# A change to a kernel

A Trainium2 kernel in Tile. Each change is traced through the code before it is run; then its result is given, and at the end why.

## The inputs

From the reference program:

~~~python
D_MODEL = 1024
BATCH = 1
SEQ = 256
DEPTH = 2
GRID_W = 64
CTX_LEN = 256
Q_BLOCK = 128
ROPE_THETA = 10000.0
EPS = 1e-6
SSM_EXPAND = 2
SSM_D_INNER = SSM_EXPAND * D_MODEL
SSM_HEAD_DIM = 64
SSM_HEADS = SSM_D_INNER // SSM_HEAD_DIM
SSM_GROUPS = 4
SSM_STATE = 128
SSM_CONV = 5
SSM_CHUNK = 128
SSM_BC = SSM_GROUPS * SSM_STATE
SSM_CONV_DIM = SSM_D_INNER + 2 * SSM_BC
GQA_HEAD_DIM = 128
GQA_HEADS = D_MODEL // GQA_HEAD_DIM
GQA_KV_HEADS = 2
GQA_GROUP = GQA_HEADS // GQA_KV_HEADS
GQA_WIDTH = GQA_HEADS * GQA_HEAD_DIM
GQA_KV_WIDTH = GQA_KV_HEADS * GQA_HEAD_DIM
DIFF_HEAD_DIM = 64
DIFF_HEADS = D_MODEL // (2 * DIFF_HEAD_DIM)
DIFF_QK_WIDTH = DIFF_HEADS * 2 * DIFF_HEAD_DIM
DIFF_V_WIDTH = DIFF_HEADS * 2 * DIFF_HEAD_DIM
N_BRANCHES = 3
FFN_HIDDEN = int(math.ceil(8 * D_MODEL / 3 / 256)) * 256
DEEPNORM_ALPHA = (2 * DEPTH) ** 0.25
DEEPNORM_BETA = (8 * DEPTH) ** -0.25
IN_WIDTH = sum(IN_SIZES)
IN_OFFSETS = tuple(int(o) for o in np.cumsum(IN_SIZES)[:-1])
~~~

The reference program's inputs, by name, type and shape:

~~~text
x: float32 [1, 256, 1024]
c: float32 [1, 1024]
ctx: float32 [1, 256, 1024]
c_ctx: float32 [1024]
ada_w: float32 [2, 1024, 6144]
ada_b: float32 [2, 6144]
w_in: float32 [2, 1024, 12864]
b_gate: float32 [2, 3072]
ssm_conv_w: float32 [2, 5, 3072]
ssm_conv_b: float32 [2, 3072]
ssm_dt_bias: float32 [2, 2, 32]
ssm_a_log: float32 [2, 2, 32]
ssm_d: float32 [2, 32]
ssm_norm_w: float32 [2, 2048]
w_ssm_out: float32 [2, 2048, 1024]
gqa_q_norm: float32 [2, 128]
gqa_k_norm: float32 [2, 128]
w_gqa_out: float32 [2, 1024, 1024]
diff_lambda: float32 [2, 4, 64]
diff_norm_w: float32 [2, 128]
w_diff_out: float32 [2, 1024, 1024]
w_o: float32 [2, 1024, 1024]
ln1_g: float32 [2, 1024]
ln1_b: float32 [2, 1024]
ffn_w_in: float32 [2, 1024, 5632]
ffn_w_out: float32 [2, 2816, 1024]
ln2_g: float32 [2, 1024]
ln2_b: float32 [2, 1024]
~~~

## The kernel

This version passes the check below. Parts that the changes do not touch are left out, as marked.

~~~python
import heapq
import math
import numpy as np
import concourse.bass as bass
import concourse.tile as tile
from concourse import mybir
F32 = mybir.dt.float32
F32R = mybir.dt.float32r
AF = mybir.ActivationFunctionType
ALU = mybir.AluOpType
AX = mybir.AxisListType
PSUM = bass.MemoryType.PSUM
DRAM = bass.MemoryType.DRAM
D = 1024
NT = 512
NL = 256
DEPTH = 2
KT = D // 128
GRID_W = 64
ROPE_THETA = 10000.0
EPS = 1e-6
HID = 2816
ALPHA = (2 * DEPTH) ** 0.25
O_Z, O_XS, O_B, O_C, O_DT = 0, 2048, 4096, 4608, 5120
O_GQ, O_GK, O_GV = 5184, 6208, 6464
O_DQ, O_DK, O_DV, O_GATE = 6720, 7744, 8768, 9792
C_ADAB, C_BG, C_CB, C_NW, C_G1, C_B1 = 0, 48, 72, 96, 112, 120
C_CW, C_G2, C_B2, C_DW, C_QN, C_KN, C_D = 128, 248, 256, 264, 265, 266, 267
NPAR = 283
NCONST = 6 * 128 + 4 * 256 + 2
SIZES = {"cst": 1, "w4": 10, "s2": 64, "s1": 18, "sh": 8, "misc": 4, "tiny": 40, "ps": 8}
SLOT = {"cst": NCONST, "w4": 1024, "s2": 512, "s1": 256, "sh": 128, "misc": 288, "tiny": 32, "ps": 512}
def host_constants():
    def tables(head_dim):
        d_axis = head_dim // 2
        inv = ROPE_THETA ** (-np.arange(0, d_axis, 2, dtype=np.float32) / np.float32(d_axis))
        inv = inv.astype(np.float32)
        t = np.arange(NL)
        r = (t // GRID_W).astype(np.float32)[:, None] * inv
        c = (t % GRID_W).astype(np.float32)[:, None] * inv
        ang = np.concatenate([r, r, c, c], axis=-1)
        reps = 128 // head_dim
        return (np.tile(np.cos(ang).T, (reps, 1)).astype(np.float32),
                np.tile(np.sin(ang).T, (reps, 1)).astype(np.float32))
    def rotation(head_dim):
        q = head_dim // 4
        m = np.zeros((128, 128), np.float32)
        for b in range(0, 128, 2 * q):
            for i in range(q):
                m[b + q + i, b + i] = -1.0
                m[b + i, b + q + i] = 1.0
        return m
    cg, sg = tables(128)
    cd, sd = tables(64)
    up = np.triu(np.ones((128, 128), np.float32))
    sel = np.zeros((128, 2), np.float32)
    for g in range(4):
        for r in range(2):
            sel[32 * g + r, r] = 1.0
    parts = [np.eye(128, dtype=np.float32), up, np.ascontiguousarray(up.T), np.ones((128, 128), np.float32),
             rotation(128), rotation(64), cg, sg, cd, sd, sel]
    return np.ascontiguousarray(np.concatenate(parts, axis=1))
class View:
    __slots__ = ("buf", "ops", "shape", "box", "dims")
    def __init__(self, buf, ops, shape, box, dims):
        self.buf, self.ops, self.shape, self.box, self.dims = buf, ops, tuple(shape), box, dims
    def _with(self, op, shape, dims=None):
        return View(self.buf, self.ops + (op,), shape, self.box, dims)
# ... lines 69 to 71 left out
        shape, dims, box = [], [], list(self.box)
# ... lines 73 to 87 left out
    def rearrange(self, pattern, **sizes):
        lhs, rhs = pattern.split("->")
        def parse(t):
            out, group = [], None
            for w in t.replace("(", " ( ").replace(")", " ) ").split():
                if w == "(":
                    group = []
                elif w == ")":
                    out.append(group)
                    group = None
                elif group is not None:
                    group.append(w)
                else:
                    out.append([w])
            return out
        size = dict(sizes)
        for names, d in zip(parse(lhs), self.shape):
            known = math.prod(size[n] for n in names if n in size)
            for n in names:
                if n not in size:
                    size[n] = d // known
        return self._with(("rearrange", pattern, sizes), [math.prod(size[n] for n in g) for g in parse(rhs)])
    def unsqueeze(self, d):
        s = list(self.shape)
        s.insert(d, 1)
        return self._with(("unsqueeze", d), s)
    def to_broadcast(self, shape):
        return self._with(("to_broadcast", shape), shape)
    def bitcast(self, dt):
        return self._with(("bitcast", dt), self.shape, self.dims)
    def real(self):
        ap = self.buf.ap
        for op in self.ops:
            if op[0] == "idx":
                ap = ap[op[1]]
            elif op[0] == "rearrange":
                ap = ap.rearrange(op[1], **op[2])
            else:
                ap = getattr(ap, op[0])(op[1])
        return ap
# ... lines 128 to 130 left out
    def __init__(self, cls, shape, dt, tag, cap):
        self.cls, self.shape, self.dt, self.tag, self.cap = cls, shape, dt, tag, cap
        self.first = self.last = None
        self.left, self.held, self.ap = 0, False, None
        self.writes, self.reads, self.groups = [], [], []
def _overlap(a, b):
    return all(x0 < y1 and y0 < x1 for (x0, x1), (y0, y1) in zip(a, b))
def _covers(a, b):
    return all(x0 <= y0 and y1 <= x1 for (x0, x1), (y0, y1) in zip(a, b))
class Op:
    __slots__ = ("eng", "fn", "args", "kw", "dur", "preds", "succs", "bufs", "need", "ready", "start", "end", "nbytes",
                 "prio", "chain")
class Plan:
    def __init__(self, sizes):
        self.sizes = sizes
        self.ops, self.bufs = [], []
        self.shift = 0
        self.vector, self.scalar = _Eng(self, "DVE", "vector"), _Eng(self, "Act", "scalar")
        self.tensor, self.gpsimd = _Eng(self, "PE", "tensor"), _Eng(self, "Pool", "gpsimd")
        self.sync = _Eng(self, "SP", "sync")
    def tile(self, cls, shape, dt, tag=None, cap=None):
        b = Buf(cls, list(shape), dt, tag, cap)
        b.seq = len(self.bufs)
        self.bufs.append(b)
        return View(b, (), shape, tuple((0, s) for s in shape), list(range(len(shape))))
    @staticmethod
    def free(v):
        return math.prod(v.shape[1:])
    def cost(self, eng, fn, out, ins, kw):
        n = self.free(out) if isinstance(out, View) else 0
        src = ins[0] if ins else None
        sp = lambda v: isinstance(v, View) and v.buf.cls == "ps"
        if eng == "PE":
            if fn == "transpose":
                return 20 + src.shape[0] * 0.68
            rhs, m = ins[1], ins[0].shape[-1]
            n = self.free(rhs)
            if rhs.buf.dt == F32R:
                return n / 2.4 + 2 if n >= 256 else 4 * n / 2.4
            c = 4 * n / 2.4 + 4
            return c * 0.28 if m <= 32 else c * 0.6 if m <= 64 else max(c, 20)
        if eng == "DVE":
            if fn == "reciprocal":
                return 60 + 6.4 * n
            if fn == "tensor_reduce":
                return 70 + 1.04 * self.free(src)
            if fn in ("tensor_scalar", "tensor_copy", "memset"):
                slow = sp(out) or sp(src)
                return 65 + (1.04 if slow else 0.52) * n
            return 70 + 1.04 * n
        if eng == "Act":
            ptr = sum(isinstance(kw.get(k), View) for k in ("bias", "scale"))
            if fn == "mul":
                ptr = sum(isinstance(v, View) for v in ins[1:])
            return 0.833 * n + (51 if sp(src) else 92) + 93 * ptr
        return 70 + 2.1 * n
    def record(self, eng, fn, args, kw):
        op = Op()
        op.eng, op.fn, op.args, op.kw = eng, fn, args, kw
        outs, ins = [], []
        rest = list(args)
        if "out" in kw:
            outs.append(kw["out"])
        else:
            outs.append(rest.pop(0))
        if "accum_out" in kw:
            outs.append(kw["accum_out"])
        ins = rest + [v for k, v in kw.items() if k not in ("out", "accum_out")]
        k = len(self.ops)
        op.nbytes = 0
        if fn == "dma_start":
            v = kw["out"] if isinstance(kw["out"], View) else kw["in_"]
            op.nbytes = 4 * math.prod(v.shape)
            op.dur = 60
        else:
            op.dur = self.cost(eng, fn, outs[0], [v for v in ins if isinstance(v, View)], kw)
        preds, bufs = set(), []
        for v in ins:
            if isinstance(v, View):
                b = v.buf
                preds.update(j for x, j in b.writes if _overlap(x, v.box))
                b.reads.append((v.box, k))
                bufs.append(b)
        for v in outs:
            if isinstance(v, View):
                b = v.buf
                preds.update(j for x, j in b.writes if _overlap(x, v.box))
                preds.update(j for x, j in b.reads if _overlap(x, v.box))
                b.writes = [w for w in b.writes if not _covers(v.box, w[0])] + [(v.box, k)]
                b.reads = [w for w in b.reads if not _covers(v.box, w[0])]
                bufs.append(b)
        if eng == "PE" and kw.get("start", True):
            v = outs[0]
            a, z = v.box[0]
            preds.update(j for x, y, j in v.buf.groups if x < z and a < y)
            v.buf.groups = [w for w in v.buf.groups if not (a <= w[0] and w[1] <= z)]
        if eng == "PE" and kw.get("stop", True):
            outs[0].buf.groups.append((*outs[0].box[0], k))
        preds.discard(k)
        op.preds = preds
        op.bufs = list(dict.fromkeys(bufs))
        for b in op.bufs:
            if b.first is None:
                b.first = k
            b.last = k
            b.left += 1
        op.prio = k + self.shift
        self.ops.append(op)
    def schedule(self):
# ... lines 240 to 265 left out
        free = {e: 0.0 for e in engines}
# ... lines 267 to 275 left out
        def allowed(b):
            if used[b.cls] >= self.sizes[b.cls]:
                return False
            if b.cap:
                key = (b.cls, b.tag)
                if count.get(key, 0) >= b.cap or fifo[key][-1] is not b:
                    return False
            if b.first > cur:
                seg = load[b.cls][cur:b.first]
                if seg.size and seg.max() + 1 > self.sizes[b.cls]:
                    return False
            return True
        def take(b):
            b.held = True
            used[b.cls] += 1
            load[b.cls][0:b.first] += 1
            if b.cap:
                key = (b.cls, b.tag)
                count[key] = count.get(key, 0) + 1
                fifo[key].pop()
        def drop(b):
            used[b.cls] -= 1
            load[b.cls][0:b.last + 1] -= 1
            if b.cap:
                count[(b.cls, b.tag)] -= 1
        left = n
        while left:
            while wait and wait[0][0] <= t:
                k = heapq.heappop(wait)[1]
                heapq.heappush(ready[ops[k].eng], (ops[k].prio, k))
# ... lines 306 to 375 left out
    def emit(self, nc, order, make_tile):
        def real(v):
            if isinstance(v, View):
                if v.buf.ap is None:
                    v.buf.ap = make_tile(v.buf)
                return v.real()
            return v
        attr = {"PE": nc.tensor, "DVE": nc.vector, "Act": nc.scalar, "Pool": nc.gpsimd, "SP": nc.sync}
        for k in order:
            op = self.ops[k]
            getattr(attr[op.eng], op.fn)(*[real(v) for v in op.args], **{a: real(v) for a, v in op.kw.items()})
class _Eng:
    def __init__(self, plan, eng, name):
        self._plan, self._eng = plan, eng
    def __getattr__(self, fn):
        return lambda *args, **kw: self._plan.record(self._eng, fn, args, kw)
def trunk(tc, x, c, cx, c_ctx, ada_w, ada_b, w_in, b_gate, conv_w, conv_b, dt_bias, a_log, ssm_d, norm_w,
# ... lines 393 to 395 left out
    V, A, T, G, S = plan.vector, plan.scalar, plan.tensor, plan.gpsimd, plan.sync
    def t2(n=512, dt=F32, tag=None, cap=None):
        return plan.tile("s2", [128, n], dt, tag, cap)
    def t1(n=256, dt=F32, tag=None, cap=None):
        return plan.tile("s1", [128, n], dt, tag, cap)
    def th(n=128, tag=None, cap=None):
        return plan.tile("sh", [128, n], F32, tag, cap)
    def tiny(n, p=128):
        return plan.tile("tiny", [p, n], F32)
    def psum(tag=None, cap=None):
        return plan.tile("ps", [128, 512], F32, tag, cap)
    def psd():
        return psum("d", 4)
    def dram(shape):
        return plan.tile("dram", shape, F32)
    cst = plan.tile("cst", [128, NCONST], F32)
    S.dma_start(out=cst, in_=consts)
    ident, up, lo, ones, rotg, rotd = [cst[:, i * 128:(i + 1) * 128] for i in range(6)]
# ... lines 414 to 417 left out
    def transpose(o, i):
        T.transpose(o, i, ident[:i.shape[0], :i.shape[0]])
    def load_raw(src, kt, cols):
        raw = plan.tile("w4", [128, kt, cols], F32, "raw", 4)
        S.dma_start(out=raw, in_=src.rearrange("(k p) c -> p k c", p=128))
        return raw
    def load_w(src, kt, cols):
        raw = load_raw(src, kt, cols)
        wh = plan.tile("w4", [128, kt, cols], F32R, "wh", 4)
        wl = plan.tile("w4", [128, kt, cols], F32R, "wl", 4)
        A.copy(wh, raw)
        V.tensor_sub(wl, raw, wh.bitcast(F32))
        return wh, wl
    def dense(ps, w, kn, xs, first=True, last=True, c0=0, cols=128):
        wh, wl = w
        s = slice(c0, c0 + cols)
        for k in range(kn):
            xh, xl = xs(k)
            T.matmul(ps, wh[:, k, s], xh, start=first and k == 0, stop=False)
            T.matmul(ps, wh[:, k, s], xl, start=False, stop=False)
            T.matmul(ps, wl[:, k, s], xh, start=False, stop=last and k == kn - 1)
    def split(h, l, src):
        A.copy(h, src)
        V.tensor_sub(l, src, h.bitcast(F32))
    def sigmoid(o, src, bias=0.0):
        A.activation(o, src, AF.Exp, scale=-1.0, bias=bias)
        A.activation(o, o, AF.Ln, bias=1.0)
        A.activation(o, o, AF.Exp, scale=-1.0)
    def rsqrt(o, src, n):
        A.activation(o, src, AF.Ln, bias=eps, scale=1.0 / n)
        A.activation(o, o, AF.Exp, scale=-0.5)
    def mm3(ps, ah, al, bh, bl, start, stop):
        T.matmul(ps, ah, bh, start=start, stop=False)
        T.matmul(ps, ah, bl, start=False, stop=False)
        T.matmul(ps, al, bh, start=False, stop=stop)
# ... lines 453 to 457 left out
        ps = psum()
# ... lines 459 to 468 left out
    def load_params(i):
        rows = [th(), th(), th()]
        r2 = lambda a: a.rearrange("(k p) -> k p", p=128)
        for o, n, src in ((C_ADAB, 48, r2(ada_b[i])), (C_BG, 24, r2(b_gate[i])), (C_CB, 24, r2(conv_b[i])),
                          (C_NW, 16, r2(norm_w[i])), (C_G1, 8, r2(ln1_g[i])), (C_B1, 8, r2(ln1_b[i]))):
# ... lines 474 to 484 left out
        ps = psum()
# ... lines 486 to 489 left out
        p = plan.tile("misc", [128, NPAR], F32)
# ... lines 491 to 515 left out
    def make_ada(i, cc):
        if i not in ada:
            ada[i] = plan.tile("misc", [128, 48, 2], F32)
        ps = psum("ada", 1)
# ... lines 520 to 532 left out
        bias = par[i][:, C_ADAB + b0:C_ADAB + b0 + 4].unsqueeze(2).to_broadcast([128, 4, 2])
        V.tensor_tensor(ada[i][:, b0:b0 + 4, :], psT[:, 0:8].rearrange("p (b r) -> p b r", r=2), bias, ALU.add)
    def mod_cols(i, m, gb):
        t = plan.tile("tiny", [128, 2, 2, KT], F32)
# ... lines 537 to 548 left out
    def alpha_cols(i, g0, b0):
        t = plan.tile("tiny", [128, 2, KT], F32)
        V.tensor_scalar(t[:, 0, :], par[i][:, g0:g0 + 8], ALPHA, None, ALU.mult)
        V.tensor_scalar(t[:, 1, :], par[i][:, b0:b0 + 8], ALPHA, None, ALU.mult)
        return t
    scT = cond_vectors()
    load_params(0)
    for cc in range(4):
# ... lines 557 to 559 left out
    xT = [(t2(NT, F32R), t2(NT, F32R)) for _ in range(KT)]
    for t in range(4):
        r = 1 if t < 2 else 0
        src = (cx if t < 2 else x)[0, (t % 2) * 128:(t % 2) * 128 + 128, :]
        ts_ = slice(t * 128, (t + 1) * 128)
# ... lines 565 to 580 left out
    for i in range(DEPTH):
        need_ctx = i < DEPTH - 1
        T0 = 0 if need_ctx else NL
        TN = NT - T0
        P, W = par[i], w_in[i]
# ... lines 586 to 589 left out
        def xcols(a, b):
            return lambda k: (xT[k][0][:, a:b], xT[k][1][:, a:b])
        def proj(col, a, cols=128, halves=False):
            w = load_w(W[:, col:col + cols], KT, cols)
            ps = psd()
            if halves and a == 0:
                dense(ps[0:cols, 0:256], w, KT, xcols(0, 256), cols=cols)
                dense(ps[0:cols, 256:512], w, KT, xcols(256, 512), cols=cols)
            else:
                dense(ps[0:cols, 0:NT - a], w, KT, xcols(a, NT), cols=cols)
            return ps
        h8 = lambda a: a.rearrange("p (h d) -> p h d", d=64)
        h4 = lambda a: a.rearrange("p (h t) -> p h t", t=128)
        fl = lambda a: a.rearrange("p c h -> p (c h)")
        tok = lambda: plan.tile("s1", [128, 4, 64], F32)
        adt_tok, dt_tok, f_tok, nf_tok, wdec, etot = [tok() for _ in range(6)]
        def do_dt():
            ps = proj(O_DT, 0, cols=64, halves=True)
            xx, e, z, pl = [t2()[0:64] for _ in range(4)]
            V.tensor_scalar(xx, ps[0:64], nega[i][:, 1:2], None, ALU.add)
            A.activation(e, xx, AF.Abs)
            A.activation(e, e, AF.Exp, scale=-1.0)
            V.tensor_scalar(xx, xx, 0.0, None, ALU.max)
            V.tensor_scalar(z, e, 2.0, None, ALU.add)
            V.reciprocal(z, z)
            V.tensor_tensor(z, z, e, ALU.mult)
            V.tensor_tensor(e, z, z, ALU.mult)
            V.tensor_scalar(pl, e, 1.0 / 17, None, ALU.mult)
            for k in (15, 13, 11, 9, 7, 5, 3):
                V.scalar_tensor_tensor(pl, pl, 1.0 / k, e, ALU.add, ALU.mult)
            V.scalar_tensor_tensor(pl, pl, 1.0, z, ALU.add, ALU.mult)
            V.scalar_tensor_tensor(xx, pl, 2.0, xx, ALU.mult, ALU.add)
            V.tensor_scalar(pl, xx, nega[i][:, 0:1], -1.0, ALU.mult, ALU.mult)
            ps2 = psum()
            for cc in range(4):
                transpose(ps2[:, cc * 64:cc * 64 + 64], pl[:, cc * 128:(cc + 1) * 128])
                transpose(ps2[:, 256 + cc * 64:320 + cc * 64], xx[:, cc * 128:(cc + 1) * 128])
            V.tensor_copy(fl(adt_tok), ps2[:, 0:256])
            A.copy(fl(dt_tok), ps2[:, 256:512])
            ps3 = psum()
            for cc in range(4):
                s = slice(cc * 128, (cc + 1) * 128)
                T.matmul(ps3[0:32, s], adt_tok[:, cc, 0:32], up, start=True, stop=True)
                T.matmul(ps3[32:64, s], adt_tok[:, cc, 32:64], lo, start=True, stop=True, tile_position=(0, 32))
            fT = t2()[0:64]
            V.tensor_copy(fT, ps3[0:64])
            G.dma_start(out=f_d, in_=fT)
            ps4 = psum()
            for cc in range(4):
                transpose(ps4[:, cc * 64:cc * 64 + 64], fT[:, cc * 128:(cc + 1) * 128])
            T.matmul(ps4[:, 256:512], ones, fl(adt_tok), start=True, stop=True)
            V.tensor_copy(fl(f_tok), ps4[:, 0:256])
            V.tensor_scalar(nf_tok, f_tok, -1.0, None, ALU.mult)
            A.activation(fl(etot), ps4[:, 256:512], AF.Exp)
            V.tensor_tensor(fl(wdec), ps4[:, 256:512], fl(f_tok), ALU.subtract)
            A.activation(fl(wdec), fl(wdec), AF.Exp)
            V.tensor_tensor(fl(wdec), fl(wdec), fl(dt_tok), ALU.mult)
        def conv(col, j, dst, a, halves=False):
            n = NT - a
            ps = proj(col, a, halves=halves)
            p3 = ps[:, 0:n].rearrange("p (s t) -> p s t", t=256)
            acc = t2(n)
            a3 = acc.rearrange("p (s t) -> p s t", t=256)
            wc = lambda k: P[:, C_CW + k * 24 + j:C_CW + k * 24 + j + 1]
            A.activation(acc, ps[:, 0:n], AF.Identity, scale=wc(2), bias=P[:, C_CB + j:C_CB + j + 1])
            for k in (0, 1, 3, 4):
                o = k - 2
                lo_, hi_ = max(0, -o), 256 - max(0, o)
                V.scalar_tensor_tensor(a3[:, :, lo_:hi_], p3[:, :, lo_ + o:hi_ + o], wc(k), a3[:, :, lo_:hi_],
                                       ALU.mult, ALU.add)
            sg = t2(n)
            sigmoid(sg, acc)
            V.tensor_tensor(dst[:, a:NT], sg, acc, ALU.mult)
        def ssm_steps():
            do_dt()
            yield
            for g in range(4):
                Bg, Cg = t2(), t2()
                conv(O_B + g * 128, 16 + g, Bg, 0, halves=(g == 0))
                yield
                conv(O_C + g * 128, 20 + g, Cg, T0, halves=(g == 0))
                yield
                xs = []
                for b in range(4):
                    xs.append(t2())
                    conv(O_XS + (g * 4 + b) * 128, g * 4 + b, xs[b], 0)
                    yield
                x_tok = {}
                for cc in range(4):
                    ps = psum()
                    for b in range(4):
                        transpose(ps[:, b * 128:(b + 1) * 128], xs[b][:, cc * 128:cc * 128 + 128])
                    x_tok[cc] = t2()
                    A.copy(x_tok[cc], ps)
                def chunk_state(cc, dr, Sp):
                    ps = psum()
                    transpose(ps[:, 0:128], Bg[:, cc * 128:cc * 128 + 128])
                    bt = th()
                    A.copy(bt, ps[:, 0:128])
                    xw = t2()
                    hs = slice(dr * 32 + g * 8, dr * 32 + g * 8 + 8)
                    V.tensor_tensor(h8(xw), h8(x_tok[cc]), wdec[:, cc, hs].unsqueeze(2).to_broadcast([128, 8, 64]),
                                    ALU.mult)
                    ps2 = psum()
                    T.matmul(ps2, bt, xw, start=True, stop=True)
                    s = t2()
                    if Sp is None:
                        A.copy(s, ps2)
                    else:
                        V.tensor_tensor(h8(s), h8(Sp), etot[:, cc, hs].unsqueeze(2).to_broadcast([128, 8, 64]),
                                        ALU.mult)
                        V.tensor_tensor(s, s, ps2, ALU.add)
                    return s
                Sf, Sb = {0: None}, {1: None}
                Sf[1] = chunk_state(0, 0, None)
                Sb[0] = chunk_state(1, 1, None)
                yield
                Sf[2] = chunk_state(1, 0, Sf[1])
                Sb[3] = chunk_state(0, 1, Sb[0])
                yield
                Sf[3] = chunk_state(2, 0, Sf[2])
                Sb[2] = chunk_state(3, 1, Sb[3])
                yield
                for cc in (range(4) if need_ctx else (2, 3)):
                    ts_ = slice(cc * 128, cc * 128 + 128)
                    psc = psum()
                    T.matmul(psc[:, 0:128], Bg[:, ts_], Cg[:, ts_], start=True, stop=True)
                    cbU, cbL = th(), th()
                    V.tensor_tensor(cbU, psc[:, 0:128], up, ALU.mult)
                    V.tensor_tensor(cbL, psc[:, 0:128], lo, ALU.mult)
                    yps = psum()
                    for hf in range(2):
                        h0 = g * 8 + hf * 4
                        fr, rb = t2(tag="row", cap=6), t2(tag="row", cap=6)
                        for dr, o in ((0, fr), (1, rb)):
                            src = f_d[dr * 32 + h0:dr * 32 + h0 + 4, ts_].unsqueeze(0).to_broadcast([128, 4, 128])
                            G.dma_start(out=h4(o), in_=src)
                        e, gm = t2(), t2()
                        for q in range(4):
                            h = h0 + q
                            qs = slice(q * 128, q * 128 + 128)
                            A.activation(e[:, qs], fr[:, qs], AF.Identity, bias=nf_tok[:, cc, h:h + 1])
                            V.scalar_tensor_tensor(e[:, qs], rb[:, qs], f_tok[:, cc, 32 + h:33 + h], e[:, qs],
                                                   ALU.subtract, ALU.min)
                        A.activation(e, e, AF.Exp)
                        for q in range(4):
                            h = h0 + q
                            qs = slice(q * 128, q * 128 + 128)
                            A.mul(gm[:, qs], cbL, dt_tok[:, cc, 32 + h:33 + h])
                            V.scalar_tensor_tensor(gm[:, qs], cbU, dt_tok[:, cc, h:h + 1], gm[:, qs],
                                                   ALU.mult, ALU.add)
                        V.tensor_tensor(e, e, gm, ALU.mult)
                        terms = [(x_tok[cc], e)]
                        cb3 = Cg[:, ts_].unsqueeze(1).to_broadcast([128, 4, 128])
                        for Sp, row in ((Sf[cc], fr), (Sb[cc], rb)):
                            if Sp is None:
                                continue
                            A.activation(row, row, AF.Exp)
                            V.tensor_tensor(h4(row), h4(row), cb3, ALU.mult)
                            terms.append((Sp, row))
                        for b in range(2):
                            for ti, (st, mv) in enumerate(terms):
                                for pr in range(2):
# ... lines 753 to 755 left out
                                    T.matmul(yps[64 * pr:64 * pr + 64, bs:bs + 128],
                                             st[:, hl * 64:hl * 64 + 64], mv[:, q * 128:(q + 1) * 128],
                                             start=(ti == 0), stop=(ti == len(terms) - 1),
                                             tile_position=(0, 64 * pr))
                        yield
                    for b in range(4):
                        j = g * 4 + b
                        V.scalar_tensor_tensor(xs[b][:, ts_], xs[b][:, ts_], P[:, C_D + j:C_D + j + 1],
                                               yps[:, b * 128:(b + 1) * 128], ALU.mult, ALU.add)
                ssum = t2(TN)
                for b in range(4):
                    ps = proj(O_Z + (g * 4 + b) * 128, T0)
                    u = t2(TN)
                    sigmoid(u, ps[:, 0:TN])
# ... lines 770 to 774 left out
                    else:
                        sq = t2(TN)
                        A.activation(sq, yb, AF.Square)
                        V.tensor_tensor(ssum, ssum, sq, ALU.add)
                    yield
                psm = psum()
                T.matmul(psm[:, 0:TN], ones, ssum, start=True, stop=True)
                rstd = t2(TN)
                rsqrt(rstd, psm[:, 0:TN], 512)
                for b in range(4):
                    j = g * 4 + b
                    yb = xs[b][:, T0:]
                    V.scalar_tensor_tensor(yb, yb, P[:, C_NW + j:C_NW + j + 1], rstd, ALU.mult, ALU.mult)
                    G.dma_start(out=y_d[j, :, 0:TN], in_=yb)
                yield
        sc_d, sc_g = 64 ** -0.5, 128 ** -0.5
        def rope(dst_h, dst_l, src, cos, sin, rot, evict):
            t = src
            if evict:
                t = t1()
                A.copy(t, src)
            ps = psum()
            T.matmul(ps[:, 0:256], rot, t, start=True, stop=True)
            o, o2 = t1(), t1()
            V.tensor_tensor(o, t, cos, ALU.mult)
            V.tensor_tensor(o2, ps[:, 0:256], sin, ALU.mult)
            V.tensor_tensor(o, o, o2, ALU.add)
            split(dst_h, dst_l, o)
        def values(col):
            ps = proj(col, 0)
            vt = t2()
            A.copy(vt, ps)
            ps2 = psum()
            for kt in range(4):
                transpose(ps2[:, kt * 128:(kt + 1) * 128], vt[:, kt * 128:(kt + 1) * 128])
            vh, vl = t2(512, F32R), t2(512, F32R)
            split(vh, vl, ps2)
            return vh, vl
        def pt_tiles(nk):
            return [[t2(512, F32R) for _ in range(nk // 256)] for _ in range(2)]
        def to_keys(p, pt, nk, half):
            ps = psum()
            for kt in range(nk // 128):
                transpose(ps[:, kt * 128:(kt + 1) * 128], p[:, kt * 128:(kt + 1) * 128])
            for m in range(nk // 256):
                view = lambda a: a.rearrange("p (k q) -> p k q", k=2)[:, :, half * 128:half * 128 + 128]
                src = ps[:, m * 256:(m + 1) * 256].rearrange("p (k q) -> p k q", q=128)
                split(view(pt[0][m]), view(pt[1][m]), src)
        def pv_mm(v, pt, nk):
            ps = psum()
            n = nk // 128
            for kt in range(n):
                ks = slice(kt * 128, (kt + 1) * 128)
                cs = slice((kt % 2) * 256, (kt % 2) * 256 + 256)
                mm3(ps[:, 0:256], v[0][:, ks], v[1][:, ks], pt[0][kt // 2][:, cs], pt[1][kt // 2][:, cs],
                    kt == 0, kt == n - 1)
            return ps
        def diff_steps():
            for hd in range(8):
                qk = []
                for col, a in ((O_DQ, T0), (O_DK, 0)):
                    n = NT - a
                    ps = proj(col + hd * 128, a)
                    h, l = t2(n, F32R), t2(n, F32R)
                    if n == NT:
                        split(h[:, 0:256], l[:, 0:256], ps[:, 0:256])
                    rope(h[:, n - 256:n], l[:, n - 256:n], ps[:, n - 256:n], cosd, sind, rotd, True)
                    qk.append((h, l))
                    yield
                (qh, ql), (kh, kl) = qk
                v = values(O_DV + hd * 128)
                yield
                for (t0, nk) in groups:
                    pt = pt_tiles(nk)
                    for half in range(2):
                        qs = slice(t0 - T0 + half * 128, t0 - T0 + half * 128 + 128)
                        p2 = [t2(nk), t2(nk)]
                        st = tiny(8)
                        Sj = [psum()[:, 0:nk], psum()[:, 0:nk]]
                        for k, (qa, ka) in enumerate(((qh, kh), (qh, kl), (ql, kh))):
                            for j in range(2):
                                r = slice(64 * j, 64 * j + 64)
                                T.matmul(Sj[j], qa[r, qs], ka[r, 0:nk], start=(k == 0), stop=(k == 2))
                        for j in range(2):
                            V.tensor_reduce(st[:, j:j + 1], Sj[j], AX.X, ALU.max)
                            V.tensor_scalar(st[:, 2 + j:3 + j], st[:, j:j + 1], -sc_d, None, ALU.mult)
                            A.activation(p2[j], Sj[j], AF.Exp, scale=sc_d, bias=st[:, 2 + j:3 + j],
                                         accum_out=st[:, 4 + j:5 + j])
                        V.reciprocal(st[:, 6:8], st[:, 4:6])
                        V.tensor_tensor(st[:, 7:8], st[:, 7:8], lam[i], ALU.mult)
                        V.tensor_scalar(p2[0], p2[0], st[:, 6:7], None, ALU.mult)
                        V.scalar_tensor_tensor(p2[0], p2[1], st[:, 7:8], p2[0], ALU.mult, ALU.add)
                        to_keys(p2[0], pt, nk, half)
                        if half == 0:
                            yield
                    ps = pv_mm(v, pt, nk)
                    sq = t1()
                    A.activation(sq, ps[:, 0:256], AF.Square)
                    psm = psum()
                    T.matmul(psm[:, 0:256], ones, sq, start=True, stop=True)
                    rs = t1()
                    rsqrt(rs, psm[:, 0:256], 128)
                    V.scalar_tensor_tensor(rs, ps[:, 0:256], P[:, C_DW:C_DW + 1], rs, ALU.mult, ALU.mult)
                    G.dma_start(out=y_d[16 + hd, :, t0 - T0:t0 - T0 + 256], in_=rs)
                    yield
        def normed(ps, n, wcol, h, l):
            sq = t2(n)
            A.activation(sq, ps[:, 0:n], AF.Square)
            psm = psum()
            T.matmul(psm[:, 0:n], ones, sq, start=True, stop=True)
            rsqrt(sq, psm[:, 0:n], 128)
            V.scalar_tensor_tensor(sq, ps[:, 0:n], P[:, wcol:wcol + 1], sq, ALU.mult, ALU.mult)
            if n == NT:
                split(h[:, 0:256], l[:, 0:256], sq[:, 0:256])
            rope(h[:, n - 256:n], l[:, n - 256:n], sq[:, n - 256:n], cosg, sing, rotg, False)
        def gqa_steps():
            for e in range(2):
                ps = proj(O_GK + e * 128, 0)
                kh, kl = t2(512, F32R), t2(512, F32R)
                normed(ps, NT, C_KN, kh, kl)
                v = values(O_GV + e * 128)
                yield
                for hq in range(e * 4, e * 4 + 4):
                    ps = proj(O_GQ + hq * 128, T0)
                    qh, ql = t2(TN, F32R), t2(TN, F32R)
                    normed(ps, TN, C_QN, qh, ql)
                    yield
                    for (t0, nk) in groups:
                        pt = pt_tiles(nk)
                        for half in range(2):
                            qs = slice(t0 - T0 + half * 128, t0 - T0 + half * 128 + 128)
                            p = t2(nk)
                            st = tiny(8)
                            Sp = psum()[:, 0:nk]
                            mm3(Sp, qh[:, qs], ql[:, qs], kh[:, 0:nk], kl[:, 0:nk], True, True)
                            V.tensor_reduce(st[:, 0:1], Sp, AX.X, ALU.max)
                            V.tensor_scalar(st[:, 1:2], st[:, 0:1], -sc_g, None, ALU.mult)
                            A.activation(p, Sp, AF.Exp, scale=sc_g, bias=st[:, 1:2], accum_out=st[:, 2:3])
                            V.reciprocal(st[:, 3:4], st[:, 2:3])
                            V.tensor_scalar(p, p, st[:, 3:4], None, ALU.mult)
                            to_keys(p, pt, nk, half)
                        ps = pv_mm(v, pt, nk)
                        yo = t1()
                        A.copy(yo, ps[:, 0:256])
                        G.dma_start(out=y_d[24 + hq, :, t0 - T0:t0 - T0 + 256], in_=yo)
                        yield
        def ada_steps():
            if i == 0:
                for cc in range(4, 12):
                    make_ada(0, cc)
                    yield
        def weave(ga, na, gb, nb):
            done = 0
            for k, _ in enumerate(ga):
                while done * na < (k + 1) * nb:
                    next(gb, None)
                    done += 1
                yield
            for _ in gb:
                yield
        def side():
            yield from weave(diff_steps(), 8 * (3 + 2 * len(groups)), ada_steps(), 8)
        ns = 1 + 4 * (6 + 3 + 2 * (4 if need_ctx else 2) + 5)
        for _ in weave(ssm_steps(), ns, side(), 8 * (3 + 2 * len(groups))):
# ... lines 939 to 943 left out
        for b, y0, yn, w_src in ((0, 0, 16, w_ssm_out), (2, 16, 8, w_diff_out), (1, 24, 8, w_gqa_out)):
            y = []
            for k in range(yn):
                yr = t2(TN, tag="yr", cap=3)
                S.dma_start(out=yr, in_=y_d[y0 + k, :, 0:TN])
                yh, yl = t2(TN, F32R), t2(TN, F32R)
                split(yh, yl, yr)
                y.append((yh, yl))
            for d in range(KT):
                ps = proj(O_GATE + b * D + d * 128, T0)
                t = t2(TN)
                sigmoid(t, ps[:, 0:TN], P[:, C_BG + b * 8 + d:C_BG + b * 8 + d + 1])
                ps = psd()
                for k0 in range(0, yn, 8):
                    w = load_w(w_src[i][k0 * 128:(k0 + 8) * 128, d * 128:(d + 1) * 128], KT, 128)
                    dense(ps[:, 0:TN], w, KT, lambda k: y[k0 + k], first=(k0 == 0), last=(k0 + 8 == yn))
                if b == 0:
                    V.tensor_tensor(m[d], t, ps[:, 0:TN], ALU.mult)
                else:
                    V.tensor_tensor(t, t, ps[:, 0:TN], ALU.mult)
                    V.tensor_tensor(m[d], m[d], t, ALU.add)
                if b == 1:
                    split(mm[d][0], mm[d][1], m[d])
        def layer_norm(rt, t0):
            s = slice(t0 - T0, t0 - T0 + 256)
            acc = t1()
            V.tensor_tensor(acc, rt[0][:, s], rt[1][:, s], ALU.add)
            for d in range(2, KT):
                V.tensor_tensor(acc, acc, rt[d][:, s], ALU.add)
            psm, psv = psum(), psum()
            T.matmul(psm[:, 0:256], ones, acc, start=True, stop=True)
            for d in range(KT):
                V.scalar_tensor_tensor(rt[d][:, s], psm[:, 0:256], -1.0 / D, rt[d][:, s], ALU.mult, ALU.add)
                sq = t1()
                A.activation(sq, rt[d][:, s], AF.Square)
                T.matmul(psv[:, 0:256], ones, sq, start=(d == 0), stop=(d == KT - 1))
            rs = t1()
            rsqrt(rs, psv[:, 0:256], D)
            return rs
        def resid(rt, d, ps, xa, gm, first):
            for (t0, r) in segs:
                s = slice(t0 - T0, t0 - T0 + 256)
                V.scalar_tensor_tensor(rt[d][:, s], ps[:, s], ada[i][:, gm * 8 + d, r:r + 1],
                                       xa[:, s] if first else rt[d][:, s], ALU.mult, ALU.add)
        def load_xa(src, d):
            xa = t2(TN, tag="xa", cap=3)
            S.dma_start(out=xa, in_=src[d, :, T0:])
            return xa
        def next_stream(rt, rs, t0, r, d, mc, ac, xn, x0, xd):
            s = slice(t0 - T0, t0 - T0 + 256)
            o = slice(t0 - x0, t0 - x0 + 256)
            v = t1()
            V.scalar_tensor_tensor(v, rt[d][:, s], mc[:, 0, r, d:d + 1], rs, ALU.mult, ALU.mult)
            A.activation(xn[d][0][:, o], v, AF.Identity, bias=mc[:, 1, r, d:d + 1])
            V.scalar_tensor_tensor(xn[d][1][:, o], v, mc[:, 1, r, d:d + 1], xn[d][0][:, o].bitcast(F32),
                                   ALU.add, ALU.subtract)
        def next_resid(rt, rs, t0, d, ac, xd):
            s = slice(t0 - T0, t0 - T0 + 256)
            xo = t1()
            V.tensor_tensor(xo, rt[d][:, s], rs, ALU.mult)
            A.activation(xo, xo, AF.Identity, scale=ac[:, 0, d:d + 1], bias=ac[:, 1, d:d + 1])
            G.dma_start(out=xd[d, :, t0:t0 + 256], in_=xo)
        def norm_stage(rt, mc, ac, x0):
# ... lines 1007 to 1009 left out
            for (t0, r) in segs:
                rs = layer_norm(rt, t0)
                rss.append(rs)
                for d in range(KT):
                    next_stream(rt, rs, t0, r, d, mc, ac, xn, x0, xd)
            for (t0, r), rs in zip(segs, rss):
                for d in range(KT):
                    next_resid(rt, rs, t0, d, ac, xd)
            return xn, xd
        mc1 = mod_cols(i, 3, (C_G1, C_B1, P))
# ... lines 1020 to 1086 left out
    for cls, n in SIZES.items():
        p = tc.tile_pool(name=cls, bufs=n, space=PSUM) if cls == "ps" else tc.tile_pool(name=cls, bufs=n)
        pools[cls] = p.__enter__()
        stack.append(p)
    dp = tc.tile_pool(name="dram", bufs=1, space=DRAM)
    pools["dram"] = dp.__enter__()
    stack.append(dp)
    def make_tile(b):
        if b.cls == "dram":
            return pools["dram"].tile(b.shape, b.dt, name=f"dram{b.seq}")
        return pools[b.cls].tile(b.shape, b.dt, name=f"{b.cls}_{b.seq}", tag=b.cls)
# ... lines 1098 to 1103 left out
_INS = ['x', 'c', 'ctx', 'c_ctx', 'ada_w', 'ada_b', 'w_in', 'b_gate', 'ssm_conv_w', 'ssm_conv_b',
# ... lines 1105 to 1107 left out
_OUT = ((1, 256, 1024), 'float32')
def kernel(**inputs):
# ... lines 1110 to 1116 left out
    for name, a in host.items():
        a = _np.ascontiguousarray(a)
        arrays[f"in_{name}_dram"] = a
        args.append(nc.dram_tensor(f"in_{name}_dram", a.shape, mybir.dt.from_np(a.dtype), kind="ExternalInput").ap())
    dt = mybir.dt.from_np(_np.dtype(_OUT[1]))
    args.append(nc.dram_tensor("out_0_dram", _OUT[0], dt, kind="ExternalOutput").ap())
# ... lines 1123 to 1127 left out
~~~

## The check

Each version is built for the chip and then run in the instruction-level simulator with its race detector on. The run must end, and the outputs must be finite and agree with the reference within bounds. A version can fail by a data race, a semaphore race, a deadlock, NaN or inf, wrong values, a read of memory that it has not written, or a refusal by the build. The simulator fills memory that was never written with NaN and refuses most reads of bytes that still belong to an earlier tile. Tile gives a tile its slot at its first write; tiles of one tag take their slots in the order in which the code first writes them, while other ready work may be reordered; a deadlock over slots is found when the kernel is built.

## Change 1, to the kernel above

~~~diff
--- before.py
+++ after.py
@@ -20,6 +20,7 @@
 ROPE_THETA = 10000.0
 EPS = 1e-6
 HID = 2816
+BIG, TINY = 3e38, 1e-37
 ALPHA = (2 * DEPTH) ** 0.25
 O_Z, O_XS, O_B, O_C, O_DT = 0, 2048, 4096, 4608, 5120
 O_GQ, O_GK, O_GV = 5184, 6208, 6464
@@ -162,7 +163,7 @@
         sp = lambda v: isinstance(v, View) and v.buf.cls == "ps"
         if eng == "PE":
             if fn == "transpose":
-                return 20 + src.shape[0] * 0.68
+                return 20 + src.shape[0] * 0.77
             rhs, m = ins[1], ins[0].shape[-1]
             n = self.free(rhs)
             if rhs.buf.dt == F32R:
@@ -170,18 +171,20 @@
             c = 4 * n / 2.4 + 4
             return c * 0.28 if m <= 32 else c * 0.6 if m <= 64 else max(c, 20)
         if eng == "DVE":
+            ptr = 62 * sum(isinstance(v, View) and self.free(v) == 1 for v in ins[1:]) if n > 1 else 0
             if fn == "reciprocal":
                 return 60 + 6.4 * n
             if fn == "tensor_reduce":
                 return 70 + 1.04 * self.free(src)
             if fn in ("tensor_scalar", "tensor_copy", "memset"):
                 slow = sp(out) or sp(src)
-                return 65 + (1.04 if slow else 0.52) * n
-            return 70 + 1.04 * n
+                return 65 + (1.04 if slow else 0.52) * n + ptr
+            return 70 + 1.04 * n + ptr
         if eng == "Act":
             ptr = sum(isinstance(kw.get(k), View) for k in ("bias", "scale"))
             if fn == "mul":
                 ptr = sum(isinstance(v, View) for v in ins[1:])
+            ptr += "accum_out" in kw
             return 0.833 * n + (51 if sp(src) else 92) + 93 * ptr
         return 70 + 2.1 * n
     def record(self, eng, fn, args, kw):
@@ -639,7 +642,9 @@
                 transpose(ps4[:, cc * 64:cc * 64 + 64], fT[:, cc * 128:(cc + 1) * 128])
             T.matmul(ps4[:, 256:512], ones, fl(adt_tok), start=True, stop=True)
             V.tensor_copy(fl(f_tok), ps4[:, 0:256])
-            V.tensor_scalar(nf_tok, f_tok, -1.0, None, ALU.mult)
+            V.tensor_scalar(nf_tok, dt_tok, TINY, None, ALU.max)
+            A.activation(fl(nf_tok), fl(nf_tok), AF.Ln)
+            V.tensor_tensor(nf_tok, nf_tok, f_tok, ALU.subtract)
             A.activation(fl(etot), ps4[:, 256:512], AF.Exp)
             V.tensor_tensor(fl(wdec), ps4[:, 256:512], fl(f_tok), ALU.subtract)
             A.activation(fl(wdec), fl(wdec), AF.Exp)
@@ -681,11 +686,13 @@
                         transpose(ps[:, b * 128:(b + 1) * 128], xs[b][:, cc * 128:cc * 128 + 128])
                     x_tok[cc] = t2()
                     A.copy(x_tok[cc], ps)
+                ps = psum()
+                bts = t2()
+                for cc in range(4):
+                    transpose(ps[:, cc * 128:cc * 128 + 128], Bg[:, cc * 128:cc * 128 + 128])
+                A.copy(bts, ps)
                 def chunk_state(cc, dr, Sp):
-                    ps = psum()
-                    transpose(ps[:, 0:128], Bg[:, cc * 128:cc * 128 + 128])
-                    bt = th()
-                    A.copy(bt, ps[:, 0:128])
+                    bt = bts[:, cc * 128:cc * 128 + 128]
                     xw = t2()
                     hs = slice(dr * 32 + g * 8, dr * 32 + g * 8 + 8)
                     V.tensor_tensor(h8(xw), h8(x_tok[cc]), wdec[:, cc, hs].unsqueeze(2).to_broadcast([128, 8, 64]),
@@ -724,21 +731,14 @@
                         for dr, o in ((0, fr), (1, rb)):
                             src = f_d[dr * 32 + h0:dr * 32 + h0 + 4, ts_].unsqueeze(0).to_broadcast([128, 4, 128])
                             G.dma_start(out=h4(o), in_=src)
-                        e, gm = t2(), t2()
-                        for q in range(4):
-                            h = h0 + q
-                            qs = slice(q * 128, q * 128 + 128)
-                            A.activation(e[:, qs], fr[:, qs], AF.Identity, bias=nf_tok[:, cc, h:h + 1])
-                            V.scalar_tensor_tensor(e[:, qs], rb[:, qs], f_tok[:, cc, 32 + h:33 + h], e[:, qs],
-                                                   ALU.subtract, ALU.min)
-                        A.activation(e, e, AF.Exp)
-                        for q in range(4):
-                            h = h0 + q
-                            qs = slice(q * 128, q * 128 + 128)
-                            A.mul(gm[:, qs], cbL, dt_tok[:, cc, 32 + h:33 + h])
-                            V.scalar_tensor_tensor(gm[:, qs], cbU, dt_tok[:, cc, h:h + 1], gm[:, qs],
-                                                   ALU.mult, ALU.add)
-                        V.tensor_tensor(e, e, gm, ALU.mult)
+                        e, eb = t2(), t2()
+                        for o, d0, row, cb in ((e, h0, fr, cbU), (eb, 32 + h0, rb, cbL)):
+                            for q in range(4):
+                                qs = slice(q * 128, q * 128 + 128)
+                                A.activation(o[:, qs], row[:, qs], AF.Exp, bias=nf_tok[:, cc, d0 + q:d0 + q + 1])
+                            V.scalar_tensor_tensor(h4(o), h4(o), BIG, cb.unsqueeze(1).to_broadcast([128, 4, 128]),
+                                                   ALU.min, ALU.mult)
+                        V.tensor_tensor(e, e, eb, ALU.add)
                         terms = [(x_tok[cc], e)]
                         cb3 = Cg[:, ts_].unsqueeze(1).to_broadcast([128, 4, 128])
                         for Sp, row in ((Sf[cc], fr), (Sb[cc], rb)):
@@ -801,15 +801,21 @@
             V.tensor_tensor(o, o, o2, ALU.add)
             split(dst_h, dst_l, o)
         def values(col):
-            ps = proj(col, 0)
-            vt = t2()
-            A.copy(vt, ps)
-            ps2 = psum()
-            for kt in range(4):
-                transpose(ps2[:, kt * 128:(kt + 1) * 128], vt[:, kt * 128:(kt + 1) * 128])
-            vh, vl = t2(512, F32R), t2(512, F32R)
-            split(vh, vl, ps2)
-            return vh, vl
+            ws = [load_w(W[k0 * 128:(k0 + 4) * 128, col:col + 256], 4, 256) for k0 in (0, 4)]
+            out = []
+            for m in range(2):
+                ps = psd()
+                for t in (2 * m, 2 * m + 1):
+                    o = ps[:, (t % 2) * 256:(t % 2) * 256 + 256]
+                    ts_ = slice(t * 128, t * 128 + 128)
+                    for k in range(KT):
+                        wh, wl = ws[k // 4]
+                        mm3(o, xT[k][0][:, ts_], xT[k][1][:, ts_], wh[:, k % 4, :], wl[:, k % 4, :],
+                            k == 0, k == KT - 1)
+                vh, vl = t2(512, F32R), t2(512, F32R)
+                split(vh, vl, ps)
+                out.append((vh, vl))
+            return out
         def pt_tiles(nk):
             return [[t2(512, F32R) for _ in range(nk // 256)] for _ in range(2)]
         def to_keys(p, pt, nk, half):
@@ -820,13 +826,14 @@
                 view = lambda a: a.rearrange("p (k q) -> p k q", k=2)[:, :, half * 128:half * 128 + 128]
                 src = ps[:, m * 256:(m + 1) * 256].rearrange("p (k q) -> p k q", q=128)
                 split(view(pt[0][m]), view(pt[1][m]), src)
-        def pv_mm(v, pt, nk):
+        def pv_mm(v, e, pt, nk):
             ps = psum()
             n = nk // 128
             for kt in range(n):
-                ks = slice(kt * 128, (kt + 1) * 128)
+                vh, vl = v[kt // 2]
+                ks = slice((kt % 2) * 256 + e * 128, (kt % 2) * 256 + e * 128 + 128)
                 cs = slice((kt % 2) * 256, (kt % 2) * 256 + 256)
-                mm3(ps[:, 0:256], v[0][:, ks], v[1][:, ks], pt[0][kt // 2][:, cs], pt[1][kt // 2][:, cs],
+                mm3(ps[:, 0:256], vh[:, ks], vl[:, ks], pt[0][kt // 2][:, cs], pt[1][kt // 2][:, cs],
                     kt == 0, kt == n - 1)
             return ps
         def diff_steps():
@@ -842,8 +849,9 @@
                     qk.append((h, l))
                     yield
                 (qh, ql), (kh, kl) = qk
-                v = values(O_DV + hd * 128)
-                yield
+                if hd % 2 == 0:
+                    v = values(O_DV + hd * 128)
+                    yield
                 for (t0, nk) in groups:
                     pt = pt_tiles(nk)
                     for half in range(2):
@@ -867,7 +875,7 @@
                         to_keys(p2[0], pt, nk, half)
                         if half == 0:
                             yield
-                    ps = pv_mm(v, pt, nk)
+                    ps = pv_mm(v, hd % 2, pt, nk)
                     sq = t1()
                     A.activation(sq, ps[:, 0:256], AF.Square)
                     psm = psum()
@@ -892,7 +900,8 @@
                 ps = proj(O_GK + e * 128, 0)
                 kh, kl = t2(512, F32R), t2(512, F32R)
                 normed(ps, NT, C_KN, kh, kl)
-                v = values(O_GV + e * 128)
+                if e == 0:
+                    v = values(O_GV)
                 yield
                 for hq in range(e * 4, e * 4 + 4):
                     ps = proj(O_GQ + hq * 128, T0)
@@ -913,7 +922,7 @@
                             V.reciprocal(st[:, 3:4], st[:, 2:3])
                             V.tensor_scalar(p, p, st[:, 3:4], None, ALU.mult)
                             to_keys(p, pt, nk, half)
-                        ps = pv_mm(v, pt, nk)
+                        ps = pv_mm(v, e, pt, nk)
                         yo = t1()
                         A.copy(yo, ps[:, 0:256])
                         G.dma_start(out=y_d[24 + hq, :, t0 - T0:t0 - T0 + 256], in_=yo)
@@ -976,9 +985,14 @@
                 V.scalar_tensor_tensor(rt[d][:, s], psm[:, 0:256], -1.0 / D, rt[d][:, s], ALU.mult, ALU.add)
                 sq = t1()
                 A.activation(sq, rt[d][:, s], AF.Square)
-                T.matmul(psv[:, 0:256], ones, sq, start=(d == 0), stop=(d == KT - 1))
+                g = 32 * (d % 4)
+                T.matmul(psv[g:g + 32, 0:256], ones[:, 0:32], sq, start=(d < 4), stop=(d >= 4), tile_position=(0, g))
+            part = t1()
+            A.copy(part, psv[:, 0:256])
+            pst = psum()
+            T.matmul(pst[:, 0:256], ones, part, start=True, stop=True)
             rs = t1()
-            rsqrt(rs, psv[:, 0:256], D)
+            rsqrt(rs, pst[:, 0:256], 32 * D)
             return rs
         def resid(rt, d, ps, xa, gm, first):
             for (t0, r) in segs:
~~~

### Trace

1. The diff, in order.
- Constants `BIG`, `TINY`.
- Cost model: transpose slope, a DVE `ptr` term, an Act `accum_out` term.
- `do_dt`: `nf_tok` becomes ln(max(dt, TINY)) − f.
- SSM setup: four transposes of `Bg` into one PSUM tile and one s2 tile `bts`; `chunk_state` slices it.
- SSM core: `e, gm` become `e, eb`, with Exp per head, clamp and mask.
- `values`: two w4 loads of [128,4,256], matmuls straight into token layout, two (vh, vl) pairs.
- `pv_mm`: new argument `e`, new slices.
- `diff_steps` and `gqa_steps`: one `values` call serves two heads.
- `layer_norm`: `psv` accumulated in four column tiles, then `part`, `pst` and a second ones matmul.

2. Cost model. `ins` reaching `cost` is filtered to Views, so `self.free(v)` is defined. For memset `ins[1:]` is empty and the sum is 0. `ptr += "accum_out" in kw` adds a bool to an int. These alter durations only; dependencies come from `preds`, which `record` builds from boxes. Parts of `schedule` are left out; a different order still respects `preds`.

3. `nf_tok`. `A.copy(fl(dt_tok), ps2[:, 256:512])` precedes `V.tensor_scalar(nf_tok, dt_tok, TINY, None, ALU.max)`; `V.tensor_copy(fl(f_tok), ps4[:, 0:256])` precedes the subtract. All are [128,4,64]. `fl` keeps the box, so Act's in-place Ln depends on the max, and the subtract depends on Ln. The floor 1e-37 is a normal fp32 number, so Ln stays about −85. All 64 columns are written, and the backward index `32 + h0 + q` reaches at most 32+31 = 63.

4. The core algebra. `ps3[0:32]` is adt.T times `up`, so forward f falls cumulatively. Forward: exp(f_t + ln dt_s − f_s) = dt_s·exp(f_t − f_s), masked by `cbU`, which keeps s ≤ t, where the exponent difference is not positive. Backward uses `lo`, `rb`, `cbL` and columns 32+. The old code took the min of both differences and then weighted by cbU·dt_f + cbL·dt_b. On each triangle the smaller difference is that direction's own, and on the diagonal both are zero: dt_f + dt_b times the diagonal of C·B. The sum `e + eb` gives the same.

5. Does the masked half make NaN? There f_t − f_s is positive and may reach hundreds, so Exp may give +inf. The next line is `V.scalar_tensor_tensor(h4(o), h4(o), BIG, ..., ALU.min, ALU.mult)`: min(inf, 3e38) = 3e38, then times a mask value of exactly 0 from `psc*up` is 0. 3e38 is below the fp32 maximum. The min comes before the multiply, so inf·0 never occurs, and kept elements are at most about dt. A transient inf inside `e` remains possible, depending on the inputs; it is consumed by the clamp and does not reach an output. Whether an intermediate inf alone is rejected is not decided by the printed lines.

6. Row reuse. `A.activation(row, row, AF.Exp)` overwrites `fr` after the four per-head reads; `b.reads` makes the overwrite depend on them. Each h4(o) instruction has box [0:512] and depends on all four writes. `cb.unsqueeze(1).to_broadcast([128, 4, 128])` is the form already used for `cb3`. Operands lie in SBUF and start at partition 0.

7. `bts`. Transposes for cc = 0, 1, 2, 3 write columns 0, 128, 256, 384 of one 2 KiB bank; nothing accumulates there, so clearing bits between them does no harm. `Bg` is full width since `conv(..., Bg, 0, ...)`. `A.copy(bts, ps)` fills all 512 columns before any `chunk_state`. `ps` is no longer used inside `chunk_state`; of the two, the closure takes only `bts`. `bt` as lhsT is [tok, state], as before.

8. `values`. First load: rows 0:512, columns col:col+256, tile [128,4,256] = 1024 elements, equal to SLOT w4. Two wh and two wl live together: four of ten w4 slots, two of each cap 4. For m = 0, t = 0: `o = ps[:, 0:256]`, lhsT `xT[k][0][:, 0:128]`, rhs `wh[:, k % 4, :]`; k = 0 starts, k = 7 stops, from ws[0] then ws[1]. Last trip t = 3 writes columns 256:512 of the second tile from tokens 384:512. Both operands are F32R, N = 256.

9. Do two groups in one bank clash? The second group's start clears the bank's bits. `preds.update(j for x, y, j in v.buf.groups ...)` makes it depend on the first group's stop, recorded earlier, and that stop ends a chain of overlapping writes. The first group is therefore complete, and the Trainium skill (PSUM) says that clearing touches bits, not data. `split(vh, vl, ps)` reads after both groups, with one PSUM input on VectorE.

10. `pv_mm`. kt = 0, e = 0: v[0], columns 0:128, tokens 0..127. kt = 1, e = 1: columns 384:512. kt = 3, e = 0: v[1], columns 256:384. This matches the layout (t%2)·256 + head·128. For diff, hd = 0 loads 0:256 and hd = 1 reuses it with e = 1; hd = 6 loads up to column O_DV + 1024 = O_GATE. For gqa, O_GV + 256 = 6720 = O_DQ, so both KV heads fit and e = 0 runs first.

11. Missing yields on odd heads. `weave` counts assume one more yield per head. With four fewer, `ga` ends early, but `for _ in gb: yield` drains `ada_steps`; the outer `weave` uses `next(gb, None)` and drains too. No step is lost.

12. Space in slots. v now holds four s2 tiles across two heads. Roughly: xT 16, SSM (Bg, Cg, xs, x_tok, bts, six states, rows, e, eb, temporaries) about 23, diff (q, k, v, pt, p2) about 14: 53 of 64. The planner's `allowed` refuses a take that would starve an earlier-first buffer. Classes and SIZES are unchanged, so SBUF bytes do not grow.

13. `layer_norm`. d = 0..3 start quadrants at partitions 0, 32, 64, 96; d = 4..7 accumulate onto the same ones with start False. The Trainium skill (PSUM) gives a zero region as bank × written quadrants, so d = 1's start leaves quadrant 0 alone. lhsT `ones[:, 0:32]` gives M = 32, and `tile_position=(0, g)` equals the output's start partition. Each quadrant row holds the sum for d and d+4; the ones matmul over 128 partitions yields 32 × total, and `rsqrt(..., 32 * D)` divides by it. `A.copy(part, ...)` depends on all four final writes through boxes. All column tiles share one row tile, so the row-tile bank conflict is absent. One more `ps` tile (`pst`, beside `psm` and `psv`) fits in the eight slots.

14. Weighing. No ordering, layout or scaling fault follows. The riskiest new access is the unclamped Exp on the masked half, closed by `BIG, ... ALU.min, ALU.mult`; next is the two-group bank in `values`, closed by the `groups` dependency. Remaining doubt lies in unseen scheduler lines and in any rejection of a transient inf. The forecast is a pass.

Verdict before the run: it passes the check (chance of passing: 83 in 100).

### Result

The version produced NaN or inf.

~~~text
NonfiniteError: dt.float32@s2_294_949_set+256:[[512, 128], [1, 128]]_acted has 2258 nonfinite elements, 13.78173828125%
~~~

## Trying a fix

Step 5 found this fault but left its rejection undecided. The 128 by 128 write at +256 in a 512-wide s2 tile fits the q = 2 Exp; 2258 elements are nonfinite. `BIG` clamps only afterwards; the repair must bound the exponent before Exp.

~~~diff
--- before.py
+++ after.py
@@ -21,5 +21,5 @@
 EPS = 1e-6
 HID = 2816
-BIG, TINY = 3e38, 1e-37
+CAP, TINY = 60.0, 1e-37
 ALPHA = (2 * DEPTH) ** 0.25
 O_Z, O_XS, O_B, O_C, O_DT = 0, 2048, 4096, 4608, 5120
@@ -736,7 +736,8 @@
                             for q in range(4):
                                 qs = slice(q * 128, q * 128 + 128)
-                                A.activation(o[:, qs], row[:, qs], AF.Exp, bias=nf_tok[:, cc, d0 + q:d0 + q + 1])
-                            V.scalar_tensor_tensor(h4(o), h4(o), BIG, cb.unsqueeze(1).to_broadcast([128, 4, 128]),
-                                                   ALU.min, ALU.mult)
+                                V.tensor_scalar(o[:, qs], row[:, qs], nf_tok[:, cc, d0 + q:d0 + q + 1], CAP,
+                                                ALU.add, ALU.min)
+                            A.activation(o, o, AF.Exp)
+                            V.tensor_tensor(h4(o), h4(o), cb.unsqueeze(1).to_broadcast([128, 4, 128]), ALU.mult)
                         V.tensor_tensor(e, e, eb, ALU.add)
                         terms = [(x_tok[cc], e)]
~~~

Each exponent is at most 60 before Exp, so the result is near 1e26 at most and a zero mask removes it. Kept exponents are at most ln dt, far below 60, so their values stand. No tile is added; the VectorE form with one pointer and one immediate is already used in `do_dt`. The remaining risk is a fault hidden behind this one, in `values`, `layer_norm` or the left-out scheduler lines, and it is modest. Chance of passing: 88 in 100.

The patched version passed the check.

The run confirms that bounding the exponent ends the fault, and the rest of the change passes with it. The patched version was not run on a chip. It cures the overflow at its source and keeps ln dt in `nf_tok` and the two-mask sum. It gives up adding the bias inside Exp: each head now has its own VectorE add and `min`, with one Exp per direction. That 60.0 is the right cap rather than one of many was not tested.

## Why change 1 failed

The rule that decides the case is that the check tests an activation's own output for infinity, not only what reaches the kernel's outputs. It comes from the message: the view that it names is an activation's result, and the clamp to `BIG` came only in a later instruction, after all four Exp writes.

Before the change, `ALU.min` of the forward and backward differences preceded Exp. On each triangle the smaller difference is not positive, so the discarded half could not overflow either.

By the code, +inf would be clamped to 3e38 and multiplied by exactly 0, so a chip's result should stay finite; only the checker objects (not run).

The trace in hindsight. Step 5 stood on the fault and let it go. It wrote that "A transient inf inside `e` remains possible", then "Whether an intermediate inf alone is rejected is not decided by the printed lines". The check lists "NaN or inf" as a failure without saying where. The step left that open, and the forecast then leaned on what reaches an output.

It also named no limit for the exponent. "may reach hundreds" was already enough against a limit near 88.7, and a `min` placed after Exp shows that infinity was expected. Step 14 then named this access the riskiest and closed it with the clamp, which reads the infinite values only after they are written.

Step 4's algebra holds for the final product, yet it compared only kept elements; the old code's `min` also bounded the discarded ones. The judgements on `values`, `pv_mm`, `bts` and `layer_norm` fit the run, since the patched version keeps those lines and passes.

To carry over. When a masked exponential is reordered so that the mask or a clamp follows Exp, make sure that the exponent cannot overflow on the discarded elements either, because the check rejects an infinity in an activation's own output even if a later instruction removes it.
